# Hybrid layer: sliding-window attention, gated linear attention, squared-ReLU feed-forward

A Trainium2 kernel in Tile, and a series of changes to it. Each change is traced through the code, then its result is given.

The kernel runs one layer over 2048 tokens, in four blocks of 512: input projections, two attention streams (`swa` and `gla`), an output projection, and a squared-ReLU feed-forward part. Dense products split each fp32 operand into a high and a low F32R part and issue three matmuls per tile into PSUM. `drive` steps a dense generator and lets `mix_stage` advance the attention streams between its steps, with DRAM scratch tensors carrying features, values and mixed rows. The last two blocks go through the feed-forward part as a pair, with seven block products per weight pair; a cost `chain` paces the preparation of set 0 and `plan` that of later sets. Tile derives all semaphores from tile accesses, and the slots of each tag pass from tile to tile in code order.

## The inputs

The reference program's inputs, by name, type and shape:

~~~text
x: float32 [1, 2048, 1024]
meta_tokens: float32 [16, 1024]
norm_mix_w: float32 [1, 1024]
w_in: float32 [1, 1024, 2320]
w_gate_up: float32 [1, 16, 256]
b_gate: float32 [1, 256]
gla_norm_w: float32 [1, 128]
sinks: float32 [1, 8]
w_out: float32 [1, 1024, 1024]
norm_ff_w: float32 [1, 1024]
w_ff1: float32 [1, 1024, 4096]
w_ff2: float32 [1, 4096, 1024]
final_norm_w: float32 [1024]
~~~

## The kernel

This version passes the check below. Parts that the changes do not touch are left out, as marked.

~~~python
import contextlib
import numpy as np
import concourse.bass as bass
import concourse.tile as tile
from concourse import mybir
F32 = mybir.dt.float32
F32R = mybir.dt.float32r
U8 = mybir.dt.uint8
U32 = mybir.dt.uint32
AF = mybir.ActivationFunctionType
ALU = mybir.AluOpType
PSUM = bass.MemoryType.PSUM
DRAM = bass.MemoryType.DRAM
P = 128
D = 1024
L = 2048
KT = 8
NM = 16
NB = 512
TB = L // NB
HALF = 1024
FF = 4096
EPS = 1e-5
VC = 656
VH = 328
LEVELS = (64, 32, 16, 8, 4, 2, 1)
F_SK, F_SQ, F_Q, F_K, F_R = 0, 1, 5, 7, 9
NFEAT = 13
class Layer:
    def __init__(self, tc, a, out):
        self.tc, self.nc, self.a, self.out = tc, tc.nc, a, out
    def consts(self, cp):
        nc, a = self.nc, self.a
        t = cp.tile([P, 35], F32, name="vecs", tag="vecs")
        nc.sync.dma_start(out=t, in_=a["vecs"])
        self.nmix, self.nff, self.nfin = t[:, 0:8], t[:, 8:16], t[:, 16:24]
        self.sinks, self.hsel, self.gn = t[:, 24:32], t[:, 32:34], t[:, 34:35]
        self.ones = cp.tile([P, P], F32, name="ones", tag="ones")
        nc.vector.memset(self.ones, 1.0)
        self.eps = cp.tile([P, 1], F32, name="eps", tag="eps")
        nc.vector.memset(self.eps, EPS)
        self.cp = cp
    def warm_up(self):
        ps = self.px.tile([P, NB], F32, name="warm", tag="sx")
        for _ in range(12):
            self.nc.tensor.matmul(ps[:, :P], lhsT=self.ones, rhs=self.ones, start=True, stop=True)
    def more_consts(self):
        nc, a, cp = self.nc, self.a, self.cp
        t = cp.tile([P, 576], F32, name="tabs", tag="tabs")
# ... lines 50 to 52 left out
        wide = self.np_.tile([P, len(LEVELS), 64], U32, name="lwide", tag="sq", bufs=3)
        nc.sync.dma_start(out=wide, in_=a["lmask"])
        self.lmask = cp.tile([P, len(LEVELS), 64], U8, name="lmask", tag="lmask")
        nc.vector.tensor_copy(self.lmask, wide)
        self.wg = cp.tile([17, 256], F32, name="wg", tag="wg")
        nc.sync.dma_start(out=self.wg, in_=a["wg"])
        self.nsink = cp.tile([P, 8], F32, name="nsink", tag="nsink")
        nc.vector.tensor_scalar(self.nsink, self.sinks, -1.0, None, ALU.mult)
    def rsqrt(self, pool, src, n, scale, out, parts=P):
        nc = self.nc
        y = pool.tile([P, NB], F32, name="ny", tag="sq", bufs=3)[:parts, :n]
        t = pool.tile([P, NB], F32, name="nt", tag="sq", bufs=3)[:parts, :n]
# ... lines 65 to 69 left out
    def sumsq_add(self, src, acc, kt, n=NB, parts=P, fast=False):
# ... lines 71 to 74 left out
        s = self.np_.tile([P, NB], F32, name="sq", tag="sq", bufs=3)[:parts, :n]
        nc.scalar.activation(s, src, AF.Square)
        (nc.vector if fast else nc.gpsimd).tensor_tensor(acc, acc, s, ALU.add)
    def rstd_bc(self, acc, n=NB, last=None):
        nc = self.nc
        ps = self.px.tile([P, NB], F32, name="psn", tag="sx")[:, :n]
# ... lines 81 to 84 left out
    def rsqrt_of(self, ps, n=NB):
        rb = self.np_.tile([P, NB], F32, name="rb", tag="rb", bufs=3)[:, :n]
        self.rsqrt(self.np_, ps, n, 1.0 / D, rb)
        return rb
    def rstd_tok(self, accs, n, out):
        nc = self.nc
        m = len(accs)
        ps = self.px.tile([P, NB], F32, name="psn", tag="sx")[:n, :m]
# ... lines 93 to 95 left out
    def split_w(self, src, n=1024):
        nc, wp = self.nc, self.wp
        raw = wp.tile([P, 1024], F32, name="raw", tag="raw")[:, :n]
        nc.sync.dma_start(out=raw, in_=src)
        wh = wp.tile([P, 1024], F32R, name="wh", tag="wh")[:, :n]
        wl = wp.tile([P, 1024], F32R, name="wl", tag="wl")[:, :n]
# ... lines 102 to 104 left out
    def unit(self, name, dt=F32R, pool=None):
        pool = pool or self.ap_
        return pool.tile([P, 1024], dt, name=name, tag=pool.name)
    def pair(self, name, dt=F32R, pool=None):
        t = self.unit(name, dt, pool)
        return t[:, :NB], t[:, NB:]
# ... lines 111 to 120 left out
    def split_scaled(self, src, w, hl):
        nc = self.nc
        h, l = hl
        nc.scalar.activation(h, src, AF.Copy, scale=w)
        nc.vector.scalar_tensor_tensor(l, src, w, h.bitcast(F32), ALU.mult, ALU.subtract)
    def mm3(self, ps, wh, wl, ah, al, first, last, skip=False):
        nc = self.nc
        nc.tensor.matmul(ps, lhsT=wh, rhs=ah, start=first, stop=False, skip_group_check=skip)
        nc.tensor.matmul(ps, lhsT=wl, rhs=ah, start=False, stop=False, skip_group_check=skip)
        nc.tensor.matmul(ps, lhsT=wh, rhs=al, start=False, stop=last, skip_group_check=skip)
    def product(self, w, act, nk=KT, k0=0, n=NB):
        wh, wl = w
        ps = self.pd.tile([P, NB], F32, name="psd", tag="d")[:, :n]
# ... lines 134 to 139 left out
    def meta_prep(self, cp):
        nc = self.nc
        self.m_sk = cp.tile([P, NM], F32, name="m_sk", tag="m_sk")
        self.m_k = cp.tile([P, 2, NM], F32, name="m_k", tag="m_k")
        self.m_v = cp.tile([NM, VC], F32, name="m_v", tag="m_v")
        xm = cp.tile([P, KT, NM], F32, name="xm", tag="xm")
        nc.sync.dma_start(out=xm, in_=self.a["meta"])
        self.macc = cp.tile([P, NM], F32, name="macc", tag="macc")
        self.um = []
        for kt in range(KT):
            t = cp.tile([P, 48], F32R, name=f"um{kt}", tag=f"um{kt}")
# ... lines 151 to 154 left out
    def meta_norm(self, cp):
        nc = self.nc
        self.rbm = cp.tile([P, NM], F32, name="rbm", tag="rbm")
        nc.vector.tensor_copy(self.rbm, self.rstd_bc(self.macc, NM))
        self.rtm = cp.tile([NM, 1], F32, name="rtm", tag="rtm")
        self.rstd_tok([self.macc], NM, self.rtm)
    def rope(self, sp, raw, cs, n):
        nc = self.nc
        sw = sp.tile([P, NB], F32, name="sw", tag="sw", bufs=1)[:, :n]
# ... lines 164 to 167 left out
    def in_prep(self, blk, between=()):
        nc, a = self.nc, self.a
        acc = self.np_.tile([P, NB], F32, name="acc", tag="acc", bufs=2)
        row = []
        for kt in range(0, KT, 2):
            x = self.wp.tile([P, 1024], F32, name="x", tag="raw")
# ... lines 174 to 183 left out
    def in_proj(self, hf, sp):
        nc, a = self.nc, self.a
        u, rb, accs, cs = [], [], [], []
        def prep(nb, between=()):
            row, acc = self.in_prep(2 * hf + nb, between)
            u.append(row)
            accs.append(acc)
        def weights(f):
            return self.split_w(a["wf"][f].rearrange("p k c -> p (k c)"))
        def evac(f, nb, ps):
            st = sp.tile([P, NB], F32, name="st", tag="st", bufs=3)
# ... lines 195 to 201 left out
        def meta_features(f, w):
            wh, wl = w
            ps = self.pd.tile([P, NB], F32, name="psd", tag="d")[:, :48]
# ... lines 205 to 223 left out
        def values(ch):
# ... lines 225 to 227 left out
            if hf == 0:
                ps = self.pd.tile([P, NB], F32, name="psd", tag="d")[:48, :VH]
# ... lines 230 to 237 left out
            for j0 in range(0, 8, 2):
                pss = [self.pd.tile([P, NB], F32, name="psd", tag="d")[:, :VH] for _ in range(2)]
# ... lines 240 to 250 left out
                for j, ps in zip((j0, j0 + 1), pss):
                    st = sp.tile([P, NB], F32, name="st", tag="st", bufs=3)[:, :VH]
# ... lines 253 to 273 left out
        for nb in range(2):
            t = sp.tile([P, 2, NB], F32, name="cs", tag="cs", bufs=2)
            nc.sync.dma_start(out=t, in_=a["cs"][2 * hf + nb])
            cs.append(t)
        for i, f in enumerate(first):
            ps = yield from self.product(ws[i], lambda k: u[1][k])
            if i == 0:
                rb.append(self.rstd_bc(accs[1]))
                rt = sp.tile([P, 8], F32, name="rt", tag="rt", bufs=2)
# ... lines 283 to 304 left out
    def swa_setup(self, cp):
        nc = self.nc
        self.kr = cp.tile([P, 4, 272], F32R, name="kr", tag="kr")
        self.vm = cp.tile([64, 2, P], F32R, name="vm", tag="vm")
        self.ptm = cp.tile([64, NB], F32R, name="ptm", tag="ptm")
        for c in range(4):
            nc.vector.tensor_scalar(self.ptm[:, c * P : (c + 1) * P], self.ones[:64], 0.0, None, ALU.mult)
        for c in range(2):
            nc.vector.tensor_scalar(self.vm[:, c, :], self.ones[:64], 0.0, None, ALU.mult)
    def swa_meta(self):
        self.split_keys(self.m_sk, slice(P, P + NM))
        for r in (0, 32):
            self.split_vals(self.m_v[:, 528:656], self.vm[r : r + NM], shift=r)
    def split_keys(self, src, cols):
        nc, kr = self.nc, self.kr
        lo, up = slice(0, 64), slice(64, P)
        a, b = src[lo], src[up]
        nc.scalar.activation(kr[lo, 0, cols], a, AF.Copy)
        nc.scalar.activation(kr[up, 2, cols], b, AF.Copy)
        nc.scalar.activation(kr[up, 1, cols], a, AF.Copy)
        nc.scalar.activation(kr[lo, 3, cols], b, AF.Copy)
        h0 = kr[lo, 0, cols].bitcast(F32)
        h1 = kr[up, 2, cols].bitcast(F32)
        nc.vector.tensor_tensor(kr[lo, 1, cols], a, h0, ALU.subtract)
        nc.vector.tensor_tensor(kr[up, 3, cols], b, h1, ALU.subtract)
        nc.vector.tensor_tensor(kr[up, 0, cols], a, h0, ALU.subtract)
        nc.vector.tensor_tensor(kr[lo, 2, cols], b, h1, ALU.subtract)
    def split_vals(self, src, dst, shift=0):
        nc = self.nc
        s = src.rearrange("p (a b) -> p a b", a=2)
        nc.scalar.activation(dst[:, :, 0:64], s, AF.Copy)
        if shift:
            hi = self.vm[0:NM, :, 0:64].bitcast(F32)
        else:
            hi = dst[:, :, 0:64].bitcast(F32)
        nc.vector.tensor_tensor(dst[:, :, 64:128], s, hi, ALU.subtract)
    def swa_load(self, b, sp):
        nc = self.nc
        blk, j = b // 4, b % 4
        ft = sp.tile([P, 5, P], F32, name="ft", tag="ft")
        nc.sync.dma_start(out=ft, in_=self.feat[blk, :, F_SK:F_Q, j * P : (j + 1) * P])
        vr = sp.tile([P, P], F32, name="vr", tag="vr", bufs=2)
        nc.sync.dma_start(out=vr, in_=self.vals[b, :, 528:656])
        return ft, vr
    def swa_prep(self, b, sp, ld, vprev):
# ... lines 350 to 353 left out
        qs = sp.tile([P, 8, P], F32R, name="qs", tag="qs")
# ... lines 355 to 360 left out
        vc = sp.tile([P, 2, P], F32R, name="vc", tag="vc", bufs=3)
        self.split_vals(vr, vc)
        vd = None
        if b:
            nc.vector.tensor_tensor(vprev, vr, vprev, ALU.subtract)
            vd = sp.tile([P, 2, P], F32R, name="vd", tag="vd", bufs=2)
            self.split_vals(vprev, vd)
        return qs, vc, vd
    def swa(self, sp):
        nc = self.nc
        while not (self.have_s and self.have_v):
            yield
        self.swa_meta()
# ... lines 374 to 376 left out
        vp, prev = None, None
        nxt = self.swa_prep(0, sp, ld, None)
        for b in range(nblk):
            qs, vc, vd = nxt
# ... lines 381 to 389 left out
            oT = sp.tile([P, 4, P], F32, name="oT", tag="oT")
            lhs = [vc] if b == 0 else [prev, vd]
            pk = []
            for kv in range(2):
                pk.append((yield from self.swa_scores(kv, sp, qs, win, mask)))
            for kv in range(2):
                yield from self.swa_values(kv, sp, pk[kv], lhs, oT)
                if kv == 0 and b + 1 < nblk:
                    nxt = self.swa_prep(b + 1, sp, ld, vr)
            nc.sync.dma_start(out=self.mix[b // 4, :, 4:8, (b % 4) * P : (b % 4 + 1) * P], in_=oT)
            self.done_s = b + 1
            prev = vc
    def swa_scores(self, kv, sp, qs, win, mask):
        nc = self.nc
        w = win.stop - win.start
        p = sp.tile([P, 4, 272], F32, name="p", tag="p", bufs=2)
        st = sp.tile([P, 6, 4], F32, name="sst", tag="sst", bufs=2)
        m, nm, es, sm, rs = (st[:, i, :] for i in range(5))
        for g in range(4):
            ps = self.px.tile([P, NB], F32, name="sc", tag="sx")[:, :w]
# ... lines 410 to 419 left out
        for g in range(4):
            nc.scalar.activation(
                p[:, g, win], p[:, g, win], AF.Exp, bias=nm[:, g : g + 1], accum_out=sm[:, g : g + 1]
            )
        nc.vector.tensor_tensor(rs, sm, es, ALU.add)
        nc.vector.reciprocal(rs, rs)
        if win.start == 0:
            nc.vector.tensor_tensor(p[:, :, 0:P], p[:, :, 0:P], p[:, :, P + NM : 272], ALU.add)
        c = slice(win.start, win.start + P + NM)
        for g in range(4):
            nc.gpsimd.tensor_scalar(p[:, g, c], p[:, g, c], rs[:, g : g + 1], 1.0, ALU.mult, ALU.mult)
        return p
    def swa_values(self, kv, sp, p, lhs, oT):
        nc = self.nc
        pt = self.px.tile([P, NB], F32, name="trm", tag="sx")
        for g in range(4):
            nc.tensor.transpose(pt[:NM, g * P : (g + 1) * P], p[:, g, P : P + NM], self.ident)
        nc.scalar.activation(self.ptm[0:NM, :], pt[:NM], AF.Copy)
        nc.vector.tensor_tensor(self.ptm[32 : 32 + NM, :], pt[:NM], self.ptm[0:NM, :].bitcast(F32), ALU.subtract)
        pt = self.px.tile([P, NB], F32, name="tr", tag="sx")
        c0 = 0 if len(lhs) == 2 else P + NM
        for g in range(4):
            nc.tensor.transpose(pt[:, g * P : (g + 1) * P], p[:, g, c0 : c0 + P], self.ident)
        ph = sp.tile([P, NB], F32R, name="ph", tag="ph")
        pl = sp.tile([P, NB], F32R, name="pl", tag="pl")
        nc.scalar.activation(ph, pt, AF.Copy)
        nc.vector.tensor_tensor(pl, pt, ph.bitcast(F32), ALU.subtract)
        yield
        yield
        pv = self.pm.tile([P, NB], F32, name="pv", tag="pv", bufs=1)
        nc.tensor.matmul(pv, lhsT=self.vm[:48, kv, :], rhs=self.ptm[:48, :], start=True, stop=False)
        for i, v in enumerate(lhs):
            if i:
                for t in (ph, pl):
                    tv = t.rearrange("p (a b) -> p a b", a=4)
                    nc.gpsimd.affine_select(
                        tv, tv, pattern=[[0, 4], [1, P]], compare_op=ALU.is_ge, fill=0.0, base=0, channel_multiplier=-1
                    )
# ... lines 458 to 462 left out
        ol = sp.tile([64, NB], F32, name="ol", tag="pl")
# ... lines 464 to 468 left out
    def log_sigmoid(self, z, out):
        nc = self.nc
        nc.scalar.activation(out, z, AF.Abs)
        nc.scalar.activation(out, out, AF.Exp, scale=-1.0)
        nc.scalar.activation(out, out, AF.Ln, bias=1.0)
        nc.vector.scalar_tensor_tensor(out, z, 0.0, out, ALU.min, ALU.subtract)
    def gla_setup(self, cp):
        nc = self.nc
        self.S = cp.tile([P, 2, 2, P], F32, name="S", tag="S")
        nc.gpsimd.memset(self.S, 0.0)
        self.qpad = cp.tile([P, 2, 2, P], F32, name="qpad", tag="qpad")
        nc.gpsimd.memset(self.qpad, 0.0)
        self.lrT = cp.tile([17, P], F32, name="lrT", tag="lrT")
        nc.vector.memset(self.lrT, 1.0)
    def gpsum(self, name):
        return self.pm.tile([P, NB], F32, name=name, tag="gl", bufs=2)
    def gates(self, gp, lr, n):
# ... lines 486 to 496 left out
        B = gp.tile([P, 2 * P], F32, name="B", tag="B")[:, : 2 * n]
        g = gp.tile([P, 2 * P], F32, name="g", tag="g", bufs=1)[:, : 2 * n]
# ... lines 499 to 502 left out
    def decayed_keys(self, gp, B, k, n):
        nc = self.nc
        kt = gp.tile([P, 2, P], F32, name="kt", tag="kl", bufs=2)[:, :, :n]
# ... lines 506 to 509 left out
    def transpose_keys(self, gp, kt, n):
# ... lines 511 to 514 left out
        kT = gp.tile([P, 2 * P], F32, name="kT", tag="kT")[:n]
# ... lines 516 to 526 left out
    def gla_load(self, b, gp):
        nc = self.nc
        qk = gp.tile([P, 4, P], F32, name="qk", tag="qk", bufs=2)
        nc.sync.dma_start(out=qk, in_=self.feat[b // 4, :, F_Q:F_R, (b % 4) * P : (b % 4 + 1) * P])
        v = gp.tile([P, 528], F32, name="v", tag="v", bufs=2)
        nc.sync.dma_start(out=v, in_=self.vals[b, :, 0:528])
        return qk, v
    def gla(self, gp):
# ... lines 535 to 538 left out
        B = yield from self.gates(gp, self.m_v[:, 512:528], NM)
# ... lines 540 to 558 left out
    def gla_level(self, li, gp, B, k):
# ... lines 560 to 562 left out
        def view(t):
            return t.rearrange("p a (n two s) -> p (a n) two s", two=2, s=s)
        Bv = view(B)
        c = Bv[:, :, 0, s - 1 : s].to_broadcast([P, 2 * nb, s])
        E = gp.tile([P, 2, P], F32, name="E", tag="E", bufs=2)
# ... lines 568 to 571 left out
        kl = gp.tile([P, 2, P], F32, name="kl", tag="kl", bufs=2)
        nc.gpsimd.tensor_tensor(kl, k, E, ALU.mult)
        ql = gp.tile([P, 2, 2, 64], F32, name="ql", tag="ql", bufs=2)
# ... lines 575 to 594 left out
    def gla_chunk(self, b, gp, qk, v):
# ... lines 596 to 598 left out
        B = yield from self.gates(gp, v[:, 512:528], P)
        nc.gpsimd.tensor_copy(self.qpad[0:64, 0], q[0:64])
        nc.gpsimd.tensor_copy(self.qpad[64:P, 1], q[64:P])
        qkp = gp.tile([P, 2, P], F32, name="qkp", tag="E", bufs=2)
# ... lines 603 to 607 left out
        dg = gp.tile([P, 4], F32, name="dg", tag="dg")
        nc.vector.tensor_copy(dg, ps[:, 0:4])
        AT = gp.tile([P, 4, P], F32, name="AT", tag="AT", bufs=1)
# ... lines 611 to 620 left out
        eB = gp.tile([P, 2, P], F32, name="eB", tag="eB", bufs=1)
        nc.scalar.activation(eB, B, AF.Exp, scale=1.0 / 16.0)
        qB = gp.tile([P, 2, P], F32, name="qB", tag="qB", bufs=1)
# ... lines 624 to 633 left out
        o = gp.tile([P, 4, P], F32, name="o", tag="o", bufs=1)
        st = gp.tile([P, 2, 4], F32, name="gst", tag="gst")
        for h in range(4):
            nc.scalar.activation(o[:, h, :], po[:, h * P : (h + 1) * P], AF.Square, accum_out=st[:, 0, h : h + 1])
        t4 = gp.tile([P, 3, 4], F32, name="t4", tag="t4")
# ... lines 639 to 660 left out
        r = gp.tile([P, 4, P], F32, name="r", tag="r")
        nc.sync.dma_start(out=r, in_=self.feat[b // 4, :, F_R:NFEAT, cols])
        rf = r.rearrange("p a b -> p (a b)")
        sg = gp.tile([P, NB], F32, name="sg", tag="sg", bufs=1)
# ... lines 665 to 671 left out
        mo = gp.tile([P, 4, P], F32, name="mo", tag="o", bufs=1)
        nc.vector.scalar_tensor_tensor(mo.rearrange("p a b -> p (a b)"), pt, self.gn, sg, ALU.mult, ALU.mult)
        nc.sync.dma_start(out=self.mix[b // 4, :, 0:4, cols], in_=mo)
    def load_mix(self, blks, mx, pool=None):
        nc = self.nc
        for i, blk in enumerate(blks):
            self.need_mix(4 * blk + 4)
            mx.append([])
            for kt in range(0, KT, 2):
                t = self.wp.tile([P, 1024], F32, name="mx", tag="raw")
# ... lines 682 to 690 left out
    def start_mix(self, blks, pool=None):
        mx = []
        return self.load_mix(blks, mx, pool), mx
# ... lines 694 to 711 left out
    def acc_tile(self):
        return self.np_.tile([P, NB], F32, name="acc", tag="acc", bufs=2)
    def trunk(self, blk, ahead_of, hid_pair, last):
# ... lines 715 to 728 left out
        def up(ff):
            w = self.split_w(a["w1"][ff].rearrange("p k c -> p (k c)"))
            ps = yield from self.product(w, lambda k: f[k])
            if not rb:
                rb.append(self.rstd_bc(accs[0]))
            r = self.np_.tile([P, NB], F32, name="fr", tag="sq", bufs=3)
            nc.vector.scalar_tensor_tensor(r, ps, 0.0, rb[0], ALU.max, ALU.mult)
            nc.scalar.activation(r, r, AF.Square)
            h, l = hid_pair(ff)
            nc.scalar.activation(h, r, AF.Copy)
            nc.vector.tensor_tensor(l, r, h.bitcast(F32), ALU.subtract)
            hid[ff // 4][ff % 4] = (h, l)
            yield
        def final(acc):
            rf = self.rstd_bc(acc)
            for m in range(KT):
                h = hs[m]
                nc.vector.scalar_tensor_tensor(h, h, self.nfin[:, m : m + 1], rf, ALU.mult, ALU.mult)
                nc.sync.dma_start(out=self.out[blk, :, m, :], in_=h)
        def down(g):
            if g == 7:
                accs[0] = self.acc_tile()
            for mp in range(4):
                w = self.split_w(a["w2"][g, mp].rearrange("p m k c -> p (m k c)"))
                for mi in range(2):
                    m = 2 * mp + mi
                    ps = yield from self.product(w, lambda k: hid[g][k], 4, 4 * mi)
                    nc.vector.tensor_tensor(hs[m], hs[m], ps, ALU.add)
                    if g == 7:
                        self.sumsq_add(hs[m], accs[0], m)
                    if g == (5 if last else 7) and m >= 4:
                        self.ahead = self.ahead or ahead_of()
                        for _ in range(3):
                            next(self.ahead[0], None)
                    yield
        yield from up(0)
        for g in range(8):
            for t in range(1, 4):
                yield from up(4 * g + t)
            if g < 7:
                yield from up(4 * g + 4)
            if last and g >= 6:
                continue
            self.half_way = last and g >= 5
            yield from down(g)
        def finish():
            final(accs[0])
        if last:
            self.left = hs, units, hid[6], hid[7]
        else:
            self.finish = finish
    def tail_pair(self, blks, ax, hb, pq):
# ... lines 781 to 798 left out
        def normed(t, j):
            nc.vector.tensor_tensor(two(t), two(t), rb[j].unsqueeze(1).to_broadcast([P, 2, NB]), ALU.mult)
        def scale(m, h):
            nc.scalar.activation(h, h, AF.Copy, scale=self.nff[:, m : m + 1])
        def after(j):
# ... lines 804 to 830 left out
        def cov_load(t):
            cov_raw[t] = self.wp.tile([P, 1024], F32, name="raw", tag="raw")
            nc.sync.dma_start(out=cov_raw[t], in_=a["w2"][6 + t // 4, t % 4].rearrange("p m k c -> p (m k c)"))
        def w_hi(src):
            wh = self.wp.tile([P, 1024], F32R, name="wh", tag="wh")
            wl = self.wp.tile([P, 1024], F32R, name="wl", tag="wl")
            nc.scalar.activation(wh, src, AF.Copy)
            return (wh, wl), lambda: nc.vector.tensor_tensor(wl, src, wh.bitcast(F32), ALU.subtract)
        def cov_split(t):
            cov_w[t], lo = w_hi(cov_raw[t])
            lo()
# ... lines 842 to 850 left out
    ):
# ... lines 852 to 854 left out
        TT = nc.vector.tensor_tensor
        W = {}
        def raw_tile(name):
            return self.wp.tile([P, 1024], F32, name=name, tag="raw")
        def w_load(j, i):
            t = W.setdefault(j, {})[f"r{i}"] = raw_tile("r")
            nc.sync.dma_start(out=t, in_=a["w1"][2 * j + i].rearrange("p k c -> p (k c)"))
        def halves_of(w):
            return [tuple(t[:, c] for t in w) for c in (lo_half, up_half)]
        def hi_a(j):
            w, W[j]["lo_a"] = w_hi(W[j]["r0"])
            W[j][1], W[j][2] = halves_of(w)
        def sums(j):
            r0, r1 = W[j]["r0"], W[j]["r1"]
            x = W[j]["x"] = raw_tile("x")
            TT(x[:, up_half], r0[:, lo_half], r1[:, lo_half], ALU.subtract)
            TT(r1[:, lo_half], r1[:, lo_half], r1[:, up_half], ALU.add)
            TT(x[:, lo_half], r1[:, lo_half], r0[:, lo_half], ALU.subtract)
        def hi_b(j):
            w, W[j]["lo_b"] = w_hi(W[j]["x"])
            W[j][6], W[j][7] = halves_of(w)
        def hi_c(j):
            w, W[j]["lo_c"] = w_hi(W[j]["r1"])
            W[j][5], W[j][4] = halves_of(w)
        def sum_d(j):
            r0 = W[j]["r0"]
            TT(r0[:, up_half], r0[:, up_half], W[j]["x"][:, lo_half], ALU.subtract)
        def hi_d(j):
            src = W[j]["r0"][:, up_half]
            h, l = self.pair("s4")
            nc.scalar.activation(h, src, AF.Copy)
            W[j][3] = h, l
            W[j]["lo_d"] = lambda: TT(l, src, h.bitcast(F32), ALU.subtract)
        lows = {}
        def hi(n, u, src):
            lows[n, u] = op_hi(n, src)
        b11, b21, b12, b22 = hu[0][:2], hu[0][2:], hu[1][:2], hu[1][2:]
        t1 = [None, None]
        def sum_1(u):
            t1[u] = self.unit("t1", F32, ax)
            TT(t1[u], b12[u], b11[u], ALU.subtract)
        def sum_2(u):
            TT(b11[u], b22[u], t1[u], ALU.subtract)
            hi(6, u, b11[u])
        def sum_3(u):
            TT(b12[u], b22[u], b12[u], ALU.subtract)
        def sum_4(u):
            TT(b21[u], b21[u], b11[u], ALU.subtract)
        add_up = lambda: (sums(0), sum_d(0))
        now = 0
        chain = [
            (3.0, 0, lambda: rb.append(self.rsqrt_of(psn))),
# ... lines 907 to 914 left out
            (1.23, 6, lambda: lows[6, 0]()),
            (0, 0, lambda: hi_a(0)),
            (1.23, 6, lambda: lows[6, 1]()),
            (1.23, 1, lambda: W[0]["lo_a"]()),
            (2.8, 0, add_up),
            (0, 0, lambda: hi_b(0)),
            (0, 0, lambda: hi(5, 0, t1[0])),
            (1.23, 0, lambda: sum_3(0)),
            (1.23, 6, lambda: W[0]["lo_b"]()),
            (0, 0, lambda: hi(5, 1, t1[1])),
            (0, 0, lambda: hi_c(0)),
            (1.23, 5, lambda: lows[5, 0]()),
# ... lines 927 to 929 left out
            (1.23, 5, lambda: W[0]["lo_c"]()),
            (0, 0, lambda: hi(7, 1, b12[1])),
            (1.23, 0, lambda: sum_4(0)),
            (1.23, 7, lambda: lows[7, 0]()),
            (1.23, 0, lambda: sum_4(1)),
            (1.23, 7, lambda: lows[7, 1]()),
            (0, 0, lambda: hi_d(0)),
            (0, 0, lambda: hi(4, 0, b21[0])),
            (0.69, 8, lambda: W[0]["lo_d"]()),
            (0, 0, lambda: hi(4, 1, b21[1])),
            (1.23, 4, lambda: lows[4, 0]()),
            (1.23, 4, lambda: lows[4, 1]()),
            (0, 0, lambda: hi(3, 0, b22[0])),
            (0, 0, lambda: hi(3, 1, b22[1])),
            (1.23, 3, lambda: lows[3, 0]()),
            (1.23, 3, lambda: lows[3, 1]()),
        ]
        budget = 0.0
        def work(us):
            nonlocal budget
            budget += us
            while chain and budget >= chain[0][0] and now >= (12 if chain[0][2] is add_up else 0):
                cost, _, fn = chain.pop(0)
                budget -= cost
                fn()
        def need(n):
            while any(c[1] == n for c in chain):
                work(max(chain[0][0] - budget, 0))
        psn, adds = None, None
        def cov_add(m, last, ps):
            TT(hs1[m], hs1[m], ps, ALU.add)
            if last and m % 2:
                nc.sync.dma_start(out=self.hone[m // 2], in_=two(units1[m // 2]))
        for i in range(16):
            g, m = i // 8, i % 8
            now = i
# ... lines 966 to 968 left out
            if i in (6, 11):
                w_load(0, int(i == 11))
            ps = self.pd.tile([P, NB], F32, name="psd", tag="d")
            wh, wl = cov_w[i // 2]
# ... lines 973 to 975 left out
            if i == 1:
                psn = self.px.tile([P, NB], F32, name="psn", tag="sx")
# ... lines 978 to 987 left out
        def f_load(u):
            t = f_state[u] = self.unit("h1", F32)
            nc.sync.dma_start(out=two(t), in_=self.hone[u])
        def f_square(u, i):
            nonlocal f_acc
            if f_acc is None:
                f_acc = self.acc_tile()
            self.sumsq_add(f_state[u][:, i * NB : (i + 1) * NB], f_acc, 2 * u + i, fast=True)
        def f_norm():
            f_state["rf"] = self.rstd_bc(f_acc)
# ... lines 998 to 1010 left out
        def pair_product(ps, w, n, first):
            wh, wl = w
            for k, (h, l) in enumerate(ops[n]):
                c = slice(k * P, (k + 1) * P)
                self.mm3(ps, wh[:, c], wl[:, c], h, l, first and k == 0, k == 3, True)
        def relu2(x):
            nc.scalar.activation(x, x, AF.Relu)
            nc.scalar.activation(x, x, AF.Square)
        def bank(i):
            pool, tag = ((self.pd, "d"), (pq, "q"))[i]
            return pool.tile([P, NB], F32, name="psq", tag=tag)
        plan = (("", "0", "", "1", "aA", "s", "bBc"), ("0", "1", "a", "A", "s", "bB", "c"))
        old = None
        def close_0(o):
            TT(o["u2"], o["u2"], o["b2"], ALU.add)
            relu2(o["u2"])
            if o["j"] >= 14:
                for i, n, t in ((0, 0, "c00"), (0, 1, "u2"), (1, 0, "s"), (1, 1, "c11")):
                    nc.sync.dma_start(out=self.hlast[2 * (o["j"] - 14) + i, :, n, :], in_=o[t])
        def to_ops(o, names):
            for n, t in names:
                nc.sync.dma_start(out=self.hops[o["j"] // 2, n, :, o["j"] % 2, :], in_=o[t])
        def close_1(o):
            o["t5"], o["t3"] = self.pair("t53", F32)
            TT(o["t5"], o["c00"], o["u2"], ALU.subtract)
            TT(o["t3"], o["c11"], o["u2"], ALU.subtract)
        def close_2(o):
            TT(o["u2"], o["c11"], o["t5"], ALU.add)
            o["t4"], _ = self.pair("t4", F32)
            TT(o["t4"], o["s"], o["u2"], ALU.subtract)
        W2 = self.second(blks, ax, hb, pq, w_hi, two)
        for j in range(16):
            o = {"j": j, "b0": bank(0), "b1": bank(1)}
            nxt = j < 15
            mids = old is not None and old["j"] < 14
            for slot, (n, b) in enumerate(((1, "b0"), (6, "b1"), (2, "b0"), (5, "b2"), (7, "b1"), (4, "b3"), (3, "b2"))):
                if n in (5, 4):
                    o[b] = bank(n == 4)
                todo = plan[min(j, 1)][slot] if nxt else ""
                for i in range(2):
                    if str(i) in todo:
                        w_load(j + 1, i)
                if mids and slot == 2:
                    to_ops(old, ((0, "c00"), (1, "s"), (2, "c11")))
                if mids and slot == 3:
                    to_ops(old, ((4, "t5"), (6, "t3")))
                if mids and slot == 4:
                    to_ops(old, ((5, "u2"), (3, "t4")))
                if j == 0:
                    need(n)
                pair_product(o[b], W[j][n], n, n in (1, 6, 5, 4))
                if j == 0:
                    work((2.72, 2.72, 2.72, 2.0, 2.72, 1.4, 9.0)[slot])
                    if slot == 5:
                        need(8)
                if slot == 0:
                    if old:
                        close_0(old)
                    if j:
                        hi_d(j)
                        W[j]["lo_c"]()
                elif slot == 1:
# ... lines 1073 to 1076 left out
                    o["s"], o["u2"] = self.pair("su", F32)
                    nc.scalar.activation(o["s"], o["b0"], AF.Copy)
                elif slot == 2:
                    TT(o["u2"], o["s"], o["b1"], ALU.add)
                    if mids:
                        close_2(old)
                elif slot == 3:
                    o["c00"], o["c11"] = self.pair("cc", F32)
                    nc.scalar.activation(o["c00"], o["b0"], AF.Relu)
                    nc.scalar.activation(o["c00"], o["c00"], AF.Square)
                elif slot == 5:
                    TT(o["s"], o["s"], o["b1"], ALU.add)
                    TT(o["c11"], o["s"], o["b2"], ALU.add)
                elif slot == 6:
                    TT(o["s"], o["s"], o["b3"], ALU.add)
                if "a" in todo:
                    hi_a(j + 1)
                if "A" in todo:
                    W[j + 1]["lo_a"]()
                if "s" in todo:
                    sums(j + 1)
                if "b" in todo:
                    hi_b(j + 1)
                if slot == 5:
                    relu2(o["c11"])
                if "B" in todo:
                    W[j + 1]["lo_b"]()
                if "c" in todo:
                    hi_c(j + 1)
                    sum_d(j + 1)
                if slot == 6:
                    relu2(o["s"])
                if j >= 2 and slot in (3, 6, 0) and later:
                    later.pop(0)()
                if j >= 14:
                    W2.before(7 * (j - 16) + slot)
            old = o
        close_0(old)
# ... lines 1115 to 1117 left out
        for _ in self.last_down(blks, hs, hid, ws, rest):
            pass
    def second(self, blks, ax, hb, pq, w_hi, two):
        return Second(self, blks, ax, hb, pq, w_hi, two)
    def last_down(self, blks, hs, hid, ws, rest):
        nc = self.nc
        def final(nb, c, acc, last):
            n = c.stop - c.start
            rf = self.rstd_bc(acc[:, c], n, last)
            o, k = None, 1024 // n
            for m in range(KT):
                h = hs[nb][m][:, c]
                if m % k == 0:
                    o = self.wp.tile([P, 1024], F32, name="o", tag="raw").rearrange("p (k c) -> p k c", k=k)
                eng = nc.gpsimd if m % 4 == 1 else nc.vector
                eng.tensor_tensor(o[:, m % k, :], h, rf, ALU.mult)
                if m % 2:
                    nc.sync.dma_start(out=self.out[blks[nb], :, m - 1 : m + 1, c], in_=o[:, m % k - 1 : m % k + 1, :])
                yield
        todo = iter(())
        for nb, c in [(0, slice(0, NB)), (1, slice(0, 256)), (1, slice(256, NB))]:
# ... lines 1139 to 1141 left out
            def weigh(m):
                h = hs[nb][m][:, c]
                nc.scalar.activation(h, h, AF.Copy, scale=self.nfin[:, m : m + 1])
            for m in range(KT):
# ... lines 1146 to 1152 left out
                if m == KT - 1 and tail:
                    sq = self.np_.tile([P, NB], F32, name="sq", tag="sq", bufs=3)[:, :n]
# ... lines 1155 to 1163 left out
            if tail:
                next(todo)
            weigh(KT - 2)
            weigh(KT - 1)
        for _ in todo:
            pass
    def drive(self, dense, until=lambda: False):
        for _ in dense:
            self.mix_stage()
            if until():
                return
    def mix_stage(self):
        for s in list(self.streams):
            if next(s, self) is self:
                self.streams.remove(s)
    def need_mix(self, n):
        while min(self.done_s, self.done_g) < n:
            self.mix_stage()
    def run(self):
# ... lines 1183 to 1189 left out
        self.half_way = False
        with (
            tc.tile_pool(name="scratch", bufs=1, space=DRAM) as dr,
            tc.tile_pool(name="const", bufs=1) as cp,
            tc.tile_pool(name="norm", bufs=1) as self.np_,
            tc.tile_pool(name="wts", bufs=3) as self.wp,
            tc.tile_pool(name="acts", bufs=16) as self.ap_,
            contextlib.ExitStack() as rest,
            tc.tile_pool(name="pd", bufs=3, space=PSUM) as self.pd,
            tc.tile_pool(name="px", bufs=2, space=PSUM) as self.px,
        ):
            self.feat = dr.tile([TB, P, NFEAT, NB], F32, name="feat", tag="feat")
            self.vals = dr.tile([L // P, P, VC], F32, name="vals", tag="vals")
            self.mix = dr.tile([TB, P, KT, NB], F32, name="mix", tag="mix")
            self.hres = dr.tile([2, P, KT, NB], F32, name="hres", tag="hres")
            self.hops = dr.tile([7, 7, P, 2, NB], F32, name="hops", tag="hops")
            self.hlast = dr.tile([4, P, 2, NB], F32, name="hlast", tag="hlast")
            self.hone = dr.tile([4, P, 2, NB], F32, name="hone", tag="hone")
            self.consts(cp)
            self.warm_up()
            with (
                tc.tile_pool(name="pm", bufs=1, space=PSUM) as self.pm,
                tc.tile_pool(name="mixc", bufs=1) as mc,
                tc.tile_pool(name="swa", bufs=1) as sp,
                tc.tile_pool(name="gla", bufs=1) as gp,
            ):
# ... lines 1216 to 1218 left out
                with tc.tile_pool(name="sa", bufs=1) as sa:
                    self.drive(self.in_proj(0, sa))
                    self.drive(self.in_proj(1, sa))
                hb = rest.enter_context(tc.tile_pool(name="hb", bufs=5, side="right"))
                self.drive(self.trunk(0, lambda: self.start_mix([1]), lambda ff: self.pair("hid", F32R, hb), False))
                ax = None
                last = self.trunk(
                    1,
                    lambda: self.start_mix([2, 3], ax),
                    lambda ff: self.pair("hid", F32R, self.ap_ if ff >= 29 else hb),
                    True,
                )
                self.drive(last, lambda: self.half_way)
                self.need_mix(16)
            with (
                tc.tile_pool(name="ax", bufs=16) as ax,
                tc.tile_pool(name="pq", bufs=3, space=PSUM) as pq,
            ):
                self.drive(last)
                self.drive(self.tail_pair([2, 3], ax, hb, pq))
class Second:
    AHEAD = 2
    ORDER = (
        (0, 0, False, "c21", ALU.add),
        (3, 3, False, "c21", ALU.add),
        (1, 1, True, "c11", ALU.add),
# ... lines 1245 to 1248 left out
    )
    def __init__(self, lay, blks, ax, hb, pq, w_hi, two):
        self.lay, self.nc, self.a, self.ax, self.hb, self.pq = lay, lay.nc, lay.a, ax, hb, pq
        self.w_hi, self.two = w_hi, two
# ... lines 1253 to 1293 left out
    def job(self, at, fn, *args):
        self.jobs.setdefault(at, []).append(lambda: fn(*args))
    def load_r(self, kp, quad):
        t = self.R[kp, quad] = self.lay.unit("rw", F32, self.ax)
        src = self.a["w2q"][2 * kp : 2 * kp + 2, :, quad * NB : (quad + 1) * NB]
        self.nc.sync.dma_start(out=self.two(t), in_=src.rearrange("k p c -> p k c"))
    def load_b(self, s):
        st = self.steps[s]
        t = self.B[s] = self.lay.unit("b", F32)
        self.nc.sync.dma_start(out=self.two(t), in_=self.lay.hops[st["kp"], st["op"]])
# ... lines 1304 to 1310 left out
    def load_hid(self, k):
        t = self.raw["h", k] = self.lay.unit("b", F32)
        self.nc.sync.dma_start(out=self.two(t), in_=self.lay.hlast[k])
    def load_w(self, mp):
        t = self.raw["w", mp] = self.lay.wp.tile([P, 1024], F32, name="raw", tag="raw")
        self.nc.sync.dma_start(out=t, in_=self.a["w2"][7, mp].rearrange("p m k c -> p (m k c)"))
# ... lines 1317 to 1322 left out
    def split_hid(self, k):
        self.hid[k] = self.split(self.raw["h", k])
    def split_ws(self, mp):
        self.ws[2 * mp : 2 * mp + 2] = self.split(self.raw["w", mp])
    def combine(self, kp, out, x, y, op):
        r = lambda n: self.R[kp, n]
        self.nc.vector.tensor_tensor(r(out), r(x), r(y), op)
    def sum_1(self, kp):
        self.combine(kp, 3, 2, 3, ALU.add)
    def sum_3(self, kp):
        self.combine(kp, 2, 0, 2, ALU.subtract)
    def sum_2(self, kp):
        self.combine(kp, 0, 3, 0, ALU.subtract)
    def sum_4(self, kp):
        self.combine(kp, 1, 1, 0, ALU.subtract)
    def sum_acc(self, out, x, y, u):
        self.nc.vector.tensor_tensor(self.acc[out][u], self.acc[x][u], self.acc[y][u], ALU.subtract)
    def prepare(self, s):
# ... lines 1341 to 1348 left out
        nc.vector.tensor_tensor(l, src, h.bitcast(F32), ALU.subtract)
    def before(self, slot):
        if slot % 2 == 0:
            self.do(slot // 2)
    def do(self, at):
        for fn in self.jobs.pop(at, ()):
            fn()
    def run(self):
# ... lines 1357 to 1360 left out
        def evict(st, bs):
            for m in range(4):
                d = self.acc[st["name"]][m // 2][:, (m % 2) * NB : (m % 2 + 1) * NB]
                nc.vector.tensor_tensor(d, d, bs[m], st["alu"])
        for s, st in enumerate(self.steps):
            i = st["bank"]
            if st["first"] and not st["cont"]:
                pool, tag = pools[i]
                banks[i] = [pool.tile([P, NB], F32, name="psw", tag=tag) for _ in range(3)]
                banks[i].append(lay.px.tile([P, NB], F32, name="psw", tag="sx"))
# ... lines 1371 to 1391 left out
def rope_tables(pos):
    inv = (1.0 / (np.float32(500000.0) ** (np.arange(0, 16, 2, dtype=np.float32) / np.float32(16)))).astype(np.float32)
    ang = (pos.astype(np.float32)[None, :] * inv[:, None]).astype(np.float32)
    c = np.ones((64, pos.size), np.float32)
    s = np.zeros((64, pos.size), np.float32)
    c[0:8] = c[8:16] = np.cos(ang)
    s[0:8] = -np.sin(ang)
    s[8:16] = np.sin(ang)
    return np.stack([np.tile(c, (2, 1)), np.tile(s, (2, 1))], axis=1)
def layout(inp):
    f = {k: np.asarray(v) for k, v in inp.items()}
    A = {}
# ... lines 1404 to 1411 left out
    A["wv"] = w[:, vc].reshape(KT, P, 2, VH).transpose(2, 1, 0, 3)
    rows = np.concatenate([np.arange(512)] + [c - 1552 + 512 for c in sq])
    A["wo"] = f["w_out"][0][rows].reshape(KT, P, KT, P).transpose(2, 1, 0, 3)
    A["w1"] = f["w_ff1"][0].reshape(KT, P, 32, P).transpose(2, 1, 0, 3)
    A["w2"] = f["w_ff2"][0].reshape(8, 4, P, 4, 2, P).transpose(0, 3, 2, 4, 1, 5)
    A["w2q"] = f["w_ff2"][0].reshape(16, 2, P, 4, 2, P).transpose(0, 2, 4, 1, 3, 5).reshape(16, P, 2048)
    A["wg"] = np.concatenate([f["w_gate_up"][0], f["b_gate"]], axis=0)
    pos = np.arange(L) + NM
    A["cs"] = rope_tables(pos).reshape(P, 2, TB, NB).transpose(2, 0, 1, 3)
    i, j = np.arange(P)[:, None], np.arange(P)[None, :]
    neg = np.float32(-1e30)
    pv = np.where(j > i, np.float32(0), neg)
    cu = np.where(j <= i, np.float32(0), neg)
# ... lines 1425 to 1433 left out
    A["lmask"] = lm
    hs = np.zeros((P, 2), np.float32)
    hs[:64, 0] = 1
    hs[64:, 1] = 1
    A["vecs"] = np.concatenate(vecs + [np.broadcast_to(f["sinks"][0], (P, 8)), hs, f["gla_norm_w"][0][:, None]], axis=1)
    return {k: np.ascontiguousarray(v) for k, v in A.items()}
def kernel(**inputs):
    import concourse.bacc as bacc
    from concourse.bass_utils import run_bass_kernel_spmd
    A = layout(inputs)
    nc = bacc.Bacc("TRN2", target_bir_lowering=False, num_devices=1)
    aps = {k: nc.dram_tensor(k, v.shape, mybir.dt.from_np(v.dtype), kind="ExternalInput").ap() for k, v in A.items()}
    out = nc.dram_tensor("out", (TB, P, KT, NB), F32, kind="ExternalOutput").ap()
    with tile.TileContext(nc) as tc:
        Layer(tc, aps, out).run()
    res = run_bass_kernel_spmd(nc, [A], core_ids=[0]).results[0]["out"]
    return np.ascontiguousarray(
        np.asarray(res).transpose(0, 3, 2, 1).reshape(1, L, D)
    )
~~~

## The check

Each version is built for the chip and then run in the instruction-level simulator with its race detector on. The run must end, and the outputs must be finite and agree with the reference within bounds. A version can fail by a data race (a PSUM bank conflict among them), a semaphore race, a deadlock, NaN or inf, wrong values, a read of memory that it has not written, or a refusal by the build. The simulator fills memory that was never written with NaN and refuses most reads of bytes that still belong to an earlier tile. Tile gives a tile its slot at its first write; tiles of one tag take their slots in the order in which the code first writes them, while other ready work may be reordered; a deadlock over slots is found when the kernel is built.

## Change 1, to the kernel above

~~~diff
--- before.py
+++ after.py
@@ -31,13 +31,13 @@
         self.tc, self.nc, self.a, self.out = tc, tc.nc, a, out
     def consts(self, cp):
         nc, a = self.nc, self.a
-        t = cp.tile([P, 35], F32, name="vecs", tag="vecs")
+        t = cp.tile([P, 39], F32, name="vecs", tag="vecs")
         nc.sync.dma_start(out=t, in_=a["vecs"])
         self.nmix, self.nff, self.nfin = t[:, 0:8], t[:, 8:16], t[:, 16:24]
-        self.sinks, self.hsel, self.gn = t[:, 24:32], t[:, 32:34], t[:, 34:35]
+        self.sinks, self.hsel, self.gn, self.hmask = t[:, 24:32], t[:, 32:34], t[:, 34:35], t[:, 35:39]
         self.ones = cp.tile([P, P], F32, name="ones", tag="ones")
         nc.vector.memset(self.ones, 1.0)
-        self.eps = cp.tile([P, 1], F32, name="eps", tag="eps")
+        self.eps = cp.tile([P, 57], F32, name="eps", tag="eps")[:, 0:1]
         nc.vector.memset(self.eps, EPS)
         self.cp = cp
     def warm_up(self):
@@ -54,7 +54,7 @@
         nc.sync.dma_start(out=wide, in_=a["lmask"])
         self.lmask = cp.tile([P, len(LEVELS), 64], U8, name="lmask", tag="lmask")
         nc.vector.tensor_copy(self.lmask, wide)
-        self.wg = cp.tile([17, 256], F32, name="wg", tag="wg")
+        self.wg = cp.tile([P, 256], F32, name="wg", tag="wg")
         nc.sync.dma_start(out=self.wg, in_=a["wg"])
         self.nsink = cp.tile([P, 8], F32, name="nsink", tag="nsink")
         nc.vector.tensor_scalar(self.nsink, self.sinks, -1.0, None, ALU.mult)
@@ -142,7 +142,7 @@
         self.m_sk = cp.tile([P, NM], F32, name="m_sk", tag="m_sk")
         self.m_k = cp.tile([P, 2, NM], F32, name="m_k", tag="m_k")
         self.m_v = cp.tile([NM, VC], F32, name="m_v", tag="m_v")
-        xm = cp.tile([P, KT, NM], F32, name="xm", tag="xm")
+        xm = cp.tile([P, NB], F32, name="xm", tag="sw", bufs=1)[:, : KT * NM].rearrange("p (k n) -> p k n", k=KT)
         nc.sync.dma_start(out=xm, in_=self.a["meta"])
         self.macc = cp.tile([P, NM], F32, name="macc", tag="macc")
         self.um = []
@@ -305,16 +305,15 @@
     def swa_setup(self, cp):
         nc = self.nc
         self.kr = cp.tile([P, 4, 272], F32R, name="kr", tag="kr")
-        self.vm = cp.tile([64, 2, P], F32R, name="vm", tag="vm")
-        self.ptm = cp.tile([64, NB], F32R, name="ptm", tag="ptm")
-        for c in range(4):
-            nc.vector.tensor_scalar(self.ptm[:, c * P : (c + 1) * P], self.ones[:64], 0.0, None, ALU.mult)
-        for c in range(2):
-            nc.vector.tensor_scalar(self.vm[:, c, :], self.ones[:64], 0.0, None, ALU.mult)
-    def swa_meta(self):
+        self.vm = cp.tile([P, 2, P], F32R, name="vm", tag="vm")
+        self.ptm = cp.tile([P, NB], F32R, name="ptm", tag="ptm")
+        self.pm4 = cp.tile([P, P], F32R, name="pm4", tag="pm4")
+    def swa_meta(self, sp):
         self.split_keys(self.m_sk, slice(P, P + NM))
-        for r in (0, 32):
-            self.split_vals(self.m_v[:, 528:656], self.vm[r : r + NM], shift=r)
+        t = sp.tile([P, P], F32, name="vr", tag="vr", bufs=2)
+        for r in range(0, P, NM):
+            self.nc.sync.dma_start(out=t[r : r + NM], in_=self.m_v[:, 528:656])
+        self.split_vals(t, self.vm)
     def split_keys(self, src, cols):
         nc, kr = self.nc, self.kr
         lo, up = slice(0, 64), slice(64, P)
@@ -329,15 +328,11 @@
         nc.vector.tensor_tensor(kr[up, 3, cols], b, h1, ALU.subtract)
         nc.vector.tensor_tensor(kr[up, 0, cols], a, h0, ALU.subtract)
         nc.vector.tensor_tensor(kr[lo, 2, cols], b, h1, ALU.subtract)
-    def split_vals(self, src, dst, shift=0):
+    def split_vals(self, src, dst):
         nc = self.nc
         s = src.rearrange("p (a b) -> p a b", a=2)
         nc.scalar.activation(dst[:, :, 0:64], s, AF.Copy)
-        if shift:
-            hi = self.vm[0:NM, :, 0:64].bitcast(F32)
-        else:
-            hi = dst[:, :, 0:64].bitcast(F32)
-        nc.vector.tensor_tensor(dst[:, :, 64:128], s, hi, ALU.subtract)
+        nc.vector.tensor_tensor(dst[:, :, 64:128], s, dst[:, :, 0:64].bitcast(F32), ALU.subtract)
     def swa_load(self, b, sp):
         nc = self.nc
         blk, j = b // 4, b % 4
@@ -370,7 +365,7 @@
         nc = self.nc
         while not (self.have_s and self.have_v):
             yield
-        self.swa_meta()
+        self.swa_meta(sp)
         nblk = L // P
         ld = self.swa_load(0, sp)
         yield
@@ -447,7 +442,7 @@
         yield
         yield
         pv = self.pm.tile([P, NB], F32, name="pv", tag="pv", bufs=1)
-        nc.tensor.matmul(pv, lhsT=self.vm[:48, kv, :], rhs=self.ptm[:48, :], start=True, stop=False)
+        nc.tensor.matmul(pv, lhsT=self.vm[:, kv, :], rhs=self.ptm, start=True, stop=False)
         for i, v in enumerate(lhs):
             if i:
                 for t in (ph, pl):
@@ -478,7 +473,7 @@
         nc.gpsimd.memset(self.S, 0.0)
         self.qpad = cp.tile([P, 2, 2, P], F32, name="qpad", tag="qpad")
         nc.gpsimd.memset(self.qpad, 0.0)
-        self.lrT = cp.tile([17, P], F32, name="lrT", tag="lrT")
+        self.lrT = cp.tile([P, P], F32, name="lrT", tag="lrT")
         nc.vector.memset(self.lrT, 1.0)
     def gpsum(self, name):
         return self.pm.tile([P, NB], F32, name=name, tag="gl", bufs=2)
@@ -1219,6 +1214,8 @@
                 with tc.tile_pool(name="sa", bufs=1) as sa:
                     self.drive(self.in_proj(0, sa))
                     self.drive(self.in_proj(1, sa))
+                pad = rest.enter_context(tc.tile_pool(name="pad", bufs=1, side="right"))
+                nc.gpsimd.memset(pad.tile([P, 56], F32, name="pad", tag="pad"), 0.0)
                 hb = rest.enter_context(tc.tile_pool(name="hb", bufs=5, side="right"))
                 self.drive(self.trunk(0, lambda: self.start_mix([1]), lambda ff: self.pair("hid", F32R, hb), False))
                 ax = None
@@ -1415,7 +1412,7 @@
     A["w1"] = f["w_ff1"][0].reshape(KT, P, 32, P).transpose(2, 1, 0, 3)
     A["w2"] = f["w_ff2"][0].reshape(8, 4, P, 4, 2, P).transpose(0, 3, 2, 4, 1, 5)
     A["w2q"] = f["w_ff2"][0].reshape(16, 2, P, 4, 2, P).transpose(0, 2, 4, 1, 3, 5).reshape(16, P, 2048)
-    A["wg"] = np.concatenate([f["w_gate_up"][0], f["b_gate"]], axis=0)
+    A["wg"] = np.concatenate([f["w_gate_up"][0], f["b_gate"], np.zeros((P - 17, 256), np.float32)], axis=0)
     pos = np.arange(L) + NM
     A["cs"] = rope_tables(pos).reshape(P, 2, TB, NB).transpose(2, 0, 1, 3)
     i, j = np.arange(P)[:, None], np.arange(P)[None, :]
@@ -1435,7 +1432,8 @@
     hs = np.zeros((P, 2), np.float32)
     hs[:64, 0] = 1
     hs[64:, 1] = 1
-    A["vecs"] = np.concatenate(vecs + [np.broadcast_to(f["sinks"][0], (P, 8)), hs, f["gla_norm_w"][0][:, None]], axis=1)
+    hm = (np.arange(P)[:, None] % 64 // NM == np.arange(4)[None, :]).astype(np.float32)
+    A["vecs"] = np.concatenate(vecs + [np.broadcast_to(f["sinks"][0], (P, 8)), hs, f["gla_norm_w"][0][:, None], hm], axis=1)
     return {k: np.ascontiguousarray(v) for k, v in A.items()}
 def kernel(**inputs):
     import concourse.bacc as bacc
~~~

The change widens `vm`, `ptm`, `wg` and `lrT` to 128 partitions, drops the zero fills of `vm` and `ptm`, fills `vm` from copies of `m_v`, puts `xm` under tag `sw`, and adds `pm4`, `hmask` and `pad`. Two things are to be checked: whether `xm` and any other `sw` tile use their slot at separate times, and whether every partition of `ptm` that the `pv` matmul reads has been written.

`meta_prep` fills `xm` with one DMA into `KT * NM` = 128 of its 512 columns, and `rope` makes the other printed tile of tag `sw`, also with `bufs=1`. Slots are shared inside one pool and tag only. Where the two meet in one pool, Tile hands the single slot on after every access of the earlier tile, so their uses do not overlap.

`ptm` now has 128 partitions, and the loop that wrote zeros into it is gone. Its remaining writers are two lines of `swa_values`: the ScalarE copy into `self.ptm[0:NM, :]`, partitions 0 to 15, and the subtraction into `self.ptm[32 : 32 + NM, :]`, partitions 32 to 47. The `pv` matmul takes `rhs=self.ptm`, all 128. Partitions 16 to 31 and 48 to 127, 96 in all, have no writer; `pm4` and `hmask` feed nothing.

`split_vals(t, self.vm)` fills all 128 partitions of `vm`, so a chip too would multiply stale rows into `pv`. The first such matmul reads memory never written.

Verdict: it reads memory that it has not written, or goes out of bounds.

Result: the version read memory that it had not written, or went out of bounds.

~~~text
RuntimeError: Attempt to read data for sbuf tensor ptm_116 (id: 11) accessed memory that's partially uninitialized
~~~

## Change 2, to the kernel above

~~~diff
--- before.py
+++ after.py
@@ -769,7 +769,6 @@
                 yield from up(4 * g + 4)
             if last and g >= 6:
                 continue
-            self.half_way = last and g >= 5
             yield from down(g)
         def finish():
             final(accs[0])
@@ -1061,8 +1060,6 @@
                 pair_product(o[b], W[j][n], n, n in (1, 6, 5, 4))
                 if j == 0:
                     work((2.72, 2.72, 2.72, 2.0, 2.72, 1.4, 9.0)[slot])
-                    if slot == 5:
-                        need(8)
                 if slot == 0:
                     if old:
                         close_0(old)
@@ -1080,6 +1077,8 @@
                     TT(o["u2"], o["s"], o["b1"], ALU.add)
                     if mids:
                         close_2(old)
+                    if nxt:
+                        hi_a(j + 1)
                 elif slot == 3:
                     o["c00"], o["c11"] = self.pair("cc", F32)
                     nc.scalar.activation(o["c00"], o["b0"], AF.Relu)
@@ -1167,11 +1166,11 @@
             weigh(KT - 1)
         for _ in todo:
             pass
-    def drive(self, dense, until=lambda: False):
-        for _ in dense:
+    def drive(self, dense, extra=1 << 30):
+        for n, _ in enumerate(dense):
             self.mix_stage()
-            if until():
-                return
+            if n % extra == extra - 1:
+                self.mix_stage()
     def mix_stage(self):
         for s in list(self.streams):
             if next(s, self) is self:
@@ -1187,7 +1186,6 @@
         self.ahead = None
         self.finish = None
         self.left = None
-        self.half_way = False
         with (
             tc.tile_pool(name="scratch", bufs=1, space=DRAM) as dr,
             tc.tile_pool(name="const", bufs=1) as cp,
@@ -1220,21 +1218,20 @@
                     self.drive(self.in_proj(0, sa))
                     self.drive(self.in_proj(1, sa))
                 hb = rest.enter_context(tc.tile_pool(name="hb", bufs=5, side="right"))
-                self.drive(self.trunk(0, lambda: self.start_mix([1]), lambda ff: self.pair("hid", F32R, hb), False))
-                ax = None
-                last = self.trunk(
-                    1,
-                    lambda: self.start_mix([2, 3], ax),
-                    lambda ff: self.pair("hid", F32R, self.ap_ if ff >= 29 else hb),
-                    True,
-                )
-                self.drive(last, lambda: self.half_way)
+                self.drive(self.trunk(0, lambda: self.start_mix([1]), lambda ff: self.pair("hid", F32R, hb), False), 4)
                 self.need_mix(16)
             with (
                 tc.tile_pool(name="ax", bufs=16) as ax,
                 tc.tile_pool(name="pq", bufs=3, space=PSUM) as pq,
             ):
-                self.drive(last)
+                self.drive(
+                    self.trunk(
+                        1,
+                        lambda: self.start_mix([2, 3], ax),
+                        lambda ff: self.pair("hid", F32R, self.ap_ if ff >= 29 else hb),
+                        True,
+                    )
+                )
                 self.drive(self.tail_pair([2, 3], ax, hb, pq))
 class Second:
     AHEAD = 2
~~~

The change runs the whole second trunk inside the `ax` and `pq` pools, gives `drive` an `extra` count, removes `need(8)`, and adds a call of `hi_a(j + 1)` in slot 2. Two things are to be checked: whether `W[0]["lo_d"]` has run before `pair_product` reads `W[0][3]`, and whether every `wh` and `wl` tile that `hi_a` makes and the code writes can get a slot.

`work` pops only `chain[0]`, so entries run in list order. `hi_d(0)` and `(0.69, 8, lambda: W[0]["lo_d"]())` stand ahead of both `lows[4, ...]` entries. `need(4)` in slot 5 runs the chain through the second of those, so both parts of `W[0][3]` are written before `pair_product` takes n = 3 in slot 6. That call also precedes `sums(1)` in slot 5, so the last reader of set 0's `r0` comes before `x` asks for its `raw` slot.

`hi_a(j + 1)` now runs twice per trip while `nxt` holds: in slots 2 and 4 at j = 0, twice in slot 2 afterwards. Its source `r0` is loaded in slot 1 or slot 0. The first call's `wh` has one access, its own ScalarE copy, and is released after it; its `wl` is never written and takes no slot. Products 1 and 2, the only ones on the `wh` that `hi_a` made for set j, lie before that call and free a slot of the three. The second call rebinds `W[j + 1][1]`, `W[j + 1][2]` and `"lo_a"` together, so products read a matched pair.

Verdict: it passes the check.

Result: the version passed the check.

## Change 3, on top of change 2

~~~diff
--- before.py
+++ after.py
@@ -899,7 +899,7 @@
             TT(b12[u], b22[u], b12[u], ALU.subtract)
         def sum_4(u):
             TT(b21[u], b21[u], b11[u], ALU.subtract)
-        add_up = lambda: (sums(0), sum_d(0))
+        add_up = lambda: sums(0)
         now = 0
         chain = [
             (3.0, 0, lambda: rb.append(self.rsqrt_of(psn))),
@@ -1060,6 +1060,8 @@
                 pair_product(o[b], W[j][n], n, n in (1, 6, 5, 4))
                 if j == 0:
                     work((2.72, 2.72, 2.72, 2.0, 2.72, 1.4, 9.0)[slot])
+                    if slot == 5:
+                        need(8)
                 if slot == 0:
                     if old:
                         close_0(old)
@@ -1077,8 +1079,6 @@
                     TT(o["u2"], o["s"], o["b1"], ALU.add)
                     if mids:
                         close_2(old)
-                    if nxt:
-                        hi_a(j + 1)
                 elif slot == 3:
                     o["c00"], o["c11"] = self.pair("cc", F32)
                     nc.scalar.activation(o["c00"], o["b0"], AF.Relu)
~~~

The change makes `add_up` call `sums(0)` alone, restores `need(8)` in slot 5, and removes the `hi_a(j + 1)` call from slot 2. Two things are to be checked: whether `hi_a(j + 1)` still runs before each `W[j + 1]["lo_a"]()`, and whether `W[0]["r0"][:, up_half]` has the lower half of `x` subtracted exactly once before `hi_d(0)` reads it.

With the slot 2 call gone, `plan` alone places `hi_a(j + 1)`. At j = 0 the entry is `"aA"` in slot 4, and the test for `"a"` stands above the test for `"A"`; from j = 1 on, `"a"` is in slot 2 and `"A"` in slot 3. `r0` is loaded in slot 1 or slot 0, before either. `need(8)` finds nothing left, because `need(4)` in the same slot has already run past `lo_d`. This place holds.

`sum_d(j)` is what subtracts `W[j]["x"][:, lo_half]` from `r0[:, up_half]`. In the version it starts from, `add_up` called it for set 0. Now `add_up` calls `sums(0)`, which writes `x` and the lower half of `r1` and leaves `r0` alone. The other call is `sum_d(j + 1)`, whose smallest argument is 1. The count for set 0 is zero.

`hi_d(0)` therefore splits the unreduced upper half into `W[0][3]`. Slot 6 multiplies it with `ops[3]` into `b2`, `close_0` adds `b2` to `u2`, and `to_ops` carries the wrong hidden units onward.

Verdict: it gives wrong values.

Result: the version gave wrong values.

~~~text
output 0 (1, 2048, 1024): relative error 1.709e-01 (under 2e-2 is asked for); farthest at (0, 1561, 794): 10.183961868286133 for -6.559384822845459
~~~
